# Two-layer hybrid encoder: convolution, attention and pooling mixer, then gated FFN

A Trainium2 kernel in Tile, and a series of changes to it. Each change is traced through the code, then its result is given.

Each layer is a list of `Job`s cut into groups of two 128-row weight tiles. SyncE loads a group into `rawp`, ScalarE (VectorE for group 0) rounds it into the high half of an `hl` tile, VectorE subtracts to get the low half, and TensorE runs three matmuls per tile for each of two row blocks, the second trailing the first by `LAG` steps except near the start of the first segment and the end of each. A step loop emits this stream and ends each step with `run_tasks`, which advances generator tasks for convolution, pooling and attention heads; `tr_free` lets at most one of the tasks that ask it transpose per step. The framework inserts the semaphores and hands out pool slots, while `tc.manual_schedule()` keeps the emitted order. PSUM is split among `acc0`, `acc1`, `trp`, `scp` and `pop`.

## The inputs

The reference program's inputs, by name, type and shape:

~~~text
x: float32 [1, 256, 2048]
w_in: float32 [2, 2048, 4608]
conv_w: float32 [2, 31, 512]
conv_b: float32 [2, 512]
conv_ln_g: float32 [2, 512]
conv_ln_b: float32 [2, 512]
pool_w: float32 [2, 4, 128, 128]
pool_scale: float32 [2, 512]
g_mix: float32 [2, 2048]
w_out: float32 [2, 2048, 2048]
g_pre_mix: float32 [2, 2048]
g_post_mix: float32 [2, 2048]
g_pre_ffn: float32 [2, 2048]
g_post_ffn: float32 [2, 2048]
w_gate: float32 [2, 2048, 5632]
w_up: float32 [2, 2048, 5632]
w_down: float32 [2, 5632, 2048]
~~~

## The kernel

This version passes the check below.

~~~python
from contextlib import ExitStack
import concourse.bass as bass
import concourse.tile as tile
from concourse import mybir
from concourse._compat import with_exitstack
F32 = mybir.dt.float32
F32R = mybir.dt.float32r
AF = mybir.ActivationFunctionType
ALU = mybir.AluOpType
AX = mybir.AxisListType
P = 128
S = 256
NT = S // P
D = 2048
KD = D // P
DEPTH = 2
C_A = 512
C_B = 1024
HALF_B = C_B // 2
HD = 64
ROT = 16
NHH = HALF_B // HD
FFN = 5632
CW = 31
CPAD = CW // 2
EPS = 1e-6
NB = 512
WIN_POOL = (2, 4, 8, 16)
LAG = 4
LEAD = 2
AHEAD = 3
RING = 8
RAW = 4
WARM = 2
@with_exitstack
def hybrid_encoder_kernel(
    ctx: ExitStack,
    tc: tile.TileContext,
    x, w_in, conv_w, conv_b, conv_ln_g, conv_ln_b, pool_w, pool_scale, g_mix,
    w_out, g_pre_mix, g_post_mix, g_pre_ffn, g_post_ffn, w_gate, w_up, w_down,
    c_ident, c_mask, c_rope, c_pool, out,
):
    nc = tc.nc
    ctx.enter_context(tc.manual_schedule())
    cst = ctx.enter_context(tc.tile_pool(name="cst", bufs=1))
    xp = ctx.enter_context(tc.tile_pool(name="xp", bufs=1))
    s4 = ctx.enter_context(tc.tile_pool(name="s4", bufs=23))
    s2 = ctx.enter_context(tc.tile_pool(name="s2", bufs=6))
    sm = ctx.enter_context(tc.tile_pool(name="sm", bufs=3))
    rawp = ctx.enter_context(tc.tile_pool(name="rawp", bufs=RAW))
    hlp = ctx.enter_context(tc.tile_pool(name="hlp", bufs=RING))
    acc0 = ctx.enter_context(tc.tile_pool(name="acc0", bufs=2, space=bass.MemoryType.PSUM))
    acc1 = ctx.enter_context(tc.tile_pool(name="acc1", bufs=2, space=bass.MemoryType.PSUM))
    trp = ctx.enter_context(tc.tile_pool(name="trp", bufs=2, space=bass.MemoryType.PSUM))
    scp = ctx.enter_context(tc.tile_pool(name="scp", bufs=1, space=bass.MemoryType.PSUM))
    pop = ctx.enter_context(tc.tile_pool(name="pop", bufs=1, space=bass.MemoryType.PSUM))
    accp = (acc0, acc1)
    class Job:
        def __init__(self, w, c0, kts, stat, done):
            self.w, self.c0, self.kts, self.stat, self.done = w, c0, kts, stat, done
            self.ps = [None, None]
    groups = []
    segments = []
    def add_jobs(jobs):
        for job in jobs:
            n = len(job.kts)
            for i in range(0, n, 2):
                groups.append((job, i))
    raw_t = {}
    hl_t = {}
    ptr = {"dma": 0, "prep": 0}
    def emit_dma(g):
        job, i = groups[g]
        k0 = job.kts[i][0]
        assert job.kts[i + 1][0] == k0 + 1
        t = rawp.tile([P, 2, NB], F32, tag="raw", name="raw")
        nc.sync.dma_start(
            t,
            job.w[k0 * P : (k0 + 2) * P, job.c0 : job.c0 + NB].rearrange(
                "(k p) n -> p k n", p=P
            ),
        )
        raw_t[g] = t
    def emit_prep(g):
        raw = raw_t.pop(g)
        hl = hlp.tile([P, 2, 2, NB], F32R, tag="hl", name="hl")
        if g == 0:
            nc.vector.tensor_copy(hl[:, 0], raw)
        else:
            nc.scalar.activation(hl[:, 0], raw, AF.Copy)
        hl_t[g] = hl
        lows.append((raw, hl))
    lows = []
    def flush_low():
        while lows:
            raw, hl = lows.pop(0)
            nc.vector.tensor_tensor(hl[:, 1], raw, hl[:, 0].bitcast(F32), ALU.subtract)
    def pump(limit, tail, low=True):
        pump_high(limit, tail)
        if low:
            flush_low()
    def pump_high(limit, tail):
        while ptr["prep"] < min(limit, len(groups)) and ptr["prep"] < tail + RING:
            while ptr["dma"] < min(ptr["prep"] + RAW, len(groups)):
                emit_dma(ptr["dma"])
                ptr["dma"] += 1
            emit_prep(ptr["prep"])
            ptr["prep"] += 1
    def emit_mm(g, t):
        job, i = groups[g]
        n = len(job.kts)
        if i == 0:
            job.ps[t] = accp[t].tile([P, NB], F32, tag=f"acc{t}", name=f"acc{t}")
        ps = job.ps[t]
        hl = hl_t[g]
        for j in range(2):
            xh, xl = job.stat(t, job.kts[i + j][1])
            first = i + j == 0
            last = i + j == n - 1
            nc.tensor.matmul(ps, xh, hl[:, 0, j], start=first, stop=False)
            nc.tensor.matmul(ps, xh, hl[:, 1, j], start=False, stop=False)
            nc.tensor.matmul(ps, xl, hl[:, 0, j], start=False, stop=last)
        if t == 1:
            hl_t.pop(g)
        if i + 2 >= n:
            job.ps[t] = None
            job.done(t, ps)
    tasks = []
    clock = {"step": 0}
    def spawn(gen, delay=0):
        tasks.append([clock["step"] + delay, gen])
    def run_tasks():
        i = 0
        while i < len(tasks):
            due, gen = tasks[i]
            if due <= clock["step"]:
                try:
                    w = next(gen)
                    tasks[i][0] = clock["step"] + (w or 1)
                except StopIteration:
                    tasks.pop(i)
                    continue
            i += 1
        clock["step"] += 1
    used = {}
    def tr_free():
        k = clock["step"]
        if used.get(k):
            return False
        used[k] = True
        return True
    def rsqrt_sum(ss, cols, name):
        part = None
        for c in range(cols - 1):
            new = sm.tile([P, 1], F32, tag="part", name="part")
            if part is None:
                nc.gpsimd.tensor_scalar(new, ss[:, c : c + 1], EPS, None, ALU.add)
            else:
                nc.gpsimd.tensor_scalar(new, ss[:, c : c + 1], part, None, ALU.add)
            part = new
        ms = sm.tile([P, 1], F32, tag="ms", name="ms")
        nc.gpsimd.tensor_scalar(
            ms, ss[:, cols - 1 : cols], EPS if part is None else part, None, ALU.add
        )
        rs = sm.tile([P, 1], F32, tag=name, name=name)
        nc.gpsimd.tensor_tensor(rs, ms, half_neg, ALU.pow)
        return rs
    def sumsq(dst, src, n):
        junk = sm.tile([P, NB], mybir.dt.bfloat16, tag="scratch", name="junk", bufs=1)
        nc.scalar.activation(junk, src, AF.Square, scale=n ** -0.5, accum_out=dst)
    def transpose4(srcs, dst, gcol):
        pst = trp.tile([P, 4, P], F32, tag="tr", name="tr")
        for j in range(4):
            nc.tensor.transpose(pst[:, j], srcs[j], ident)
        if gcol is None:
            nc.scalar.activation(dst[:, 0], pst, AF.Copy)
            nc.vector.tensor_tensor(dst[:, 1], pst, dst[:, 0].bitcast(F32), ALU.subtract)
        else:
            for j in range(4):
                g = gT[:, gcol + j : gcol + j + 1]
                nc.scalar.activation(dst[:, 0, j], pst[:, j], AF.Copy, scale=g)
            for j in range(4):
                g = gT[:, gcol + j : gcol + j + 1]
                nc.vector.scalar_tensor_tensor(
                    dst[:, 1, j], pst[:, j], g, dst[:, 0, j].bitcast(F32),
                    ALU.mult, ALU.subtract,
                )
    def blocks4(ap):
        return [ap[:, j * P : (j + 1) * P] for j in range(4)]
    def hl_tile(name):
        return s4.tile([P, 2, 4, P], F32R, tag="s4", name=name)
    def buf4(name, shape=(P, NT, NB)):
        return s4.tile(list(shape), F32, tag="s4", name=name)
    xT = {}
    yT = {}
    yB = {}
    fT = {}
    rs_in = {}
    def stat_of(store):
        def stat(t, k):
            tl = store[t, k // 4]
            return tl[:, 0, k % 4], tl[:, 1, k % 4]
        return stat
    def xT_first(t, b):
        d = hl_tile("xT")
        transpose4(blocks4(xt[t, b]), d, 4 * b)
        xT[t, b] = d
    outs = {}
    oss = {}
    gpost = {}
    def load_gain(src, l, dst):
        for h in range(2):
            g = s4.tile([P, 2, NB], F32, tag="s4", name="gain")
            nc.sync.dma_start(
                g, src[l, h * 1024 : (h + 1) * 1024].rearrange("(a n) -> a n", a=2)
                .partition_broadcast(P)
            )
            dst[h] = g
    def out_chunk_final(t, n):
        o = outs[n][:, t]
        if n == 0:
            oss[t] = sm.tile([P, 4], F32, tag=f"oss{t}", name="oss")
        sumsq(oss[t][:, n : n + 1], o, D)
        gain = gpost[n // 2][:, n % 2]
        if n < 2 + (t == 0):
            nc.gpsimd.tensor_tensor(o, o, gain, ALU.mult)
            scaled[t, n] = o
        elif n == 2:
            scaled[t, n] = o
        else:
            og = s2.tile([P, NB], F32, tag="s2", name="og")
            nc.vector.tensor_tensor(og, o, gain, ALU.mult)
            scaled[t, n] = og
    scaled = {}
    rs_post = {}
    def residual_scale(t):
        rs_post[t] = rsqrt_sum(oss[t], 4, f"rsp{t}")
    def late_gain():
        o = scaled[1, 2]
        nc.vector.tensor_tensor(o, o, gpost[1][:, 0], ALU.mult)
    def x_update(t, n):
        nc.vector.scalar_tensor_tensor(
            xt[t, n], scaled[t, n], rs_post[t], xt[t, n], ALU.mult, ALU.add
        )
    def x_store(t, n):
        nc.sync.dma_start(
            out[0, t * P : (t + 1) * P, n * NB : (n + 1) * NB], xt[t, n]
        )
    def xT_next(t, n, gcol):
        d = hl_tile("xT")
        transpose4(blocks4(xt[t, n]), d, gcol + 4 * n)
        xT[t, n] = d
    ssx = {}
    def pre_sumsq(t, ns):
        if 0 in ns:
            ssx[t] = sm.tile([P, 4], F32, tag="ssx", name="ssx")
        for n in ns:
            sumsq(ssx[t][:, n : n + 1], xt[t, n], D)
    def pre_scale(t):
        ss = ssx[t]
        rs_in[t] = rsqrt_sum(ss, 4, f"rsin{t}")
    def mixer_jobs(l):
        st = {}
        bc = {}
        def load_layer():
            st["base"] = clock["step"] - 8
            pq = s4.tile([P, 2, NB], F32, tag="s4", name="pq")
            psc = pq[:, 0]
            nc.sync.dma_start(psc, pool_scale[l].partition_broadcast(P))
            pw = pq[:, 1].rearrange("p (g d) -> p g d", g=4)
            nc.sync.dma_start(pw, pool_w[l].rearrange("g c d -> c g d"))
            bc.update(psc=psc, pw=pw, pm=[])
            yield 3
            for t in range(NT):
                m = s4.tile([P, 4, S], F32, tag="s4", name="pm")
                nc.sync.dma_start(m, c_pool[:, t * P : (t + 1) * P].rearrange("g p s -> p g s"))
                bc["pm"].append(m)
                yield 4
            yield 8
            lnp = s4.tile([P, 2, NB], F32, tag="s4", name="lnp")
            nc.sync.dma_start(lnp[:, 0], conv_ln_g[l].partition_broadcast(P))
            nc.sync.dma_start(lnp[:, 1], conv_ln_b[l].partition_broadcast(P))
            bc["lnp"] = lnp
        def gate_done(t, ps):
            if t == 0:
                st["sig"] = buf4("sig")
            nc.scalar.activation(st["sig"][:, t], ps, AF.Sigmoid, scale=rs_in[t])
        def a_done(t, ps):
            if t == 0:
                st["h"] = buf4("h")
                st["hT"] = buf4("hT", (P, 4, S))
            nc.vector.scalar_tensor_tensor(
                st["h"][:, t], ps, rs_in[t], st["sig"][:, t], ALU.mult, ALU.mult
            )
            spawn(a_transpose(t), 2)
        def a_transpose(t):
            pst = trp.tile([P, 4, P], F32, tag="tr", name="tr")
            for j in range(4):
                nc.tensor.transpose(pst[:, j], st["h"][:, t, j * P : (j + 1) * P], ident)
            nc.scalar.activation(
                st["hT"][:, :, t * P : (t + 1) * P], pst, AF.Copy
            )
            if t == NT - 1:
                spawn(conv_task(), 1)
            return
            yield
        def conv_task():
            acc = buf4("cacc", (P, 4, S))
            n = 0
            for k in [CPAD] + [k for k in range(CW) if k != CPAD]:
                lo, hi = max(0, CPAD - k), min(S, S + CPAD - k)
                for c in range(4):
                    w = cwT[:, c, l * CW + k : l * CW + k + 1]
                    src = st["hT"][:, c, lo + k - CPAD : hi + k - CPAD]
                    if k == CPAD:
                        b = gT[:, G_CB + l * 4 + c : G_CB + l * 4 + c + 1]
                        nc.vector.tensor_scalar(acc[:, c], src, w, b, ALU.mult, ALU.add)
                    else:
                        nc.vector.scalar_tensor_tensor(
                            acc[:, c, lo:hi], src, w, acc[:, c, lo:hi], ALU.mult, ALU.add
                        )
                    n += 1
                    if n % 7 in (0, 3):
                        yield
            yA = buf4("yA")
            st["yA"] = yA
            for t in range(NT):
                yield 2
                pst = trp.tile([P, 4, P], F32, tag="tr", name="tr")
                for c in range(4):
                    nc.tensor.transpose(pst[:, c], acc[:, c, t * P : (t + 1) * P], ident)
                yield
                bs = sm.tile([P, 6], F32, tag="bs", name="bs")
                nc.vector.bn_stats(bs, pst.rearrange("p a b -> p (a b)"))
                mv = sm.tile([P, 2], F32, tag="mv", name="mv")
                nc.vector.bn_aggr(mv, bs)
                ve = sm.tile([P, 1], F32, tag="ve", name="ve")
                nc.gpsimd.tensor_scalar(ve, mv[:, 1:2], EPS, None, ALU.add)
                rstd = sm.tile([P, 1], F32, tag="rstd", name="rstd")
                nc.gpsimd.tensor_tensor(rstd, ve, half_neg, ALU.pow)
                yield
                y = yA[:, t]
                nc.vector.tensor_scalar(
                    y, pst.rearrange("p a b -> p (a b)"), mv[:, 0:1], rstd,
                    ALU.subtract, ALU.mult,
                )
                nc.vector.tensor_tensor(y, y, bc["lnp"][:, 0], ALU.mult)
                nc.vector.tensor_tensor(y, y, bc["lnp"][:, 1], ALU.add)
            yield 1
            for t in range(NT):
                nc.scalar.activation(yA[:, t], yA[:, t], AF.Silu)
            for t in range(NT):
                y = yA[:, t]
                ss = sm.tile([P, 1], F32, tag="ssA", name="ssA")
                sumsq(ss, y, C_A)
                rs = rsqrt_sum(ss, 1, "rsA")
                yield
                nc.scalar.activation(y, y, AF.Copy, scale=rs)
                yield
                while not tr_free():
                    yield
                d = hl_tile("yTA")
                transpose4(blocks4(y), d, G_MX + l * KD)
                yT[t, 0] = d
        def pool_done(t, ps):
            if t == 0:
                st["u"] = buf4("u")
            nc.scalar.activation(st["u"][:, t], ps, AF.Copy, scale=rs_in[t])
            if t == NT - 1:
                spawn(pool_task(), 2)
        def pool_task():
            pT = buf4("pT", (P, 4, S))
            for hf in range(2):
                pst = trp.tile([P, 2, S], F32, tag="tr", name="tr")
                for gi in range(2):
                    g = 2 * hf + gi
                    for t in range(NT):
                        nc.tensor.matmul(
                            pst[:, gi], st["u"][:, t, g * P : (g + 1) * P],
                            bc["pm"][t][:, g], start=t == 0, stop=t == NT - 1,
                        )
                nc.scalar.activation(pT[:, 2 * hf : 2 * hf + 2], pst, AF.Copy)
                yield
            yC = buf4("yC")
            yield
            for t in range(NT):
                pst = trp.tile([P, 4, P], F32, tag="tr", name="tr")
                for g in range(4):
                    nc.tensor.matmul(
                        pst[:, g], pT[:, g, t * P : (t + 1) * P], bc["pw"][:, g],
                        start=True, stop=True,
                    )
                y = yC[:, t]
                nc.vector.tensor_tensor(
                    y, pst.rearrange("p a b -> p (a b)"), bc["psc"], ALU.mult
                )
                ss = sm.tile([P, 1], F32, tag="ssC", name="ssC")
                sumsq(ss, y, C_A)
                rs = rsqrt_sum(ss, 1, "rsC")
                yield 2
                nc.scalar.activation(y, y, AF.Copy, scale=rs)
                yield
            while clock["step"] < st["base"] + 62:
                yield
            for t in range(NT):
                while not tr_free():
                    yield
                d = hl_tile("yTC")
                transpose4(blocks4(yC[:, t]), d, G_MX + l * KD + 12)
                yT[t, 3] = d
                yield
        def qk_done(which, hf):
            def done(t, ps):
                if t == 0:
                    st[which, hf] = buf4(which)
                    st[which + "T", hf] = [
                        s4.tile([P, 4, S], F32R, tag="s4", name=which + "T") for _ in range(2)
                    ]
                z = st[which, hf][:, t]
                nc.scalar.activation(z, ps, AF.Copy, scale=rs_in[t])
                zr = z.rearrange("p (h e) -> p h e", e=HD)[:, :, :ROT]
                pr = ps.rearrange("p (h e) -> p h e", e=HD)[:, :, :ROT]
                tab = sm.tile([P, 2, NHH, ROT], F32, tag="scratch", name="rtmp", bufs=1)
                for c in range(2):
                    cb = rope[:, t, c].unsqueeze(1).to_broadcast([P, NHH, ROT])
                    nc.vector.scalar_tensor_tensor(
                        tab[:, c], pr, rs_in[t], cb, ALU.mult, ALU.mult
                    )
                hr = ROT // 2
                nc.vector.tensor_tensor(
                    zr[:, :, :hr], tab[:, 0, :, :hr], tab[:, 1, :, hr:], ALU.subtract
                )
                nc.vector.tensor_tensor(
                    zr[:, :, hr:], tab[:, 0, :, hr:], tab[:, 1, :, :hr], ALU.add
                )
                used[clock["step"] + 3] = True
                spawn(qk_transpose(which, hf, t), 3)
            return done
        def qk_transpose(which, hf, t):
            pst = trp.tile([P, 4, P], F32, tag="tr", name="tr")
            for j in range(4):
                nc.tensor.transpose(
                    pst[:, j], st[which, hf][:, t, j * P : (j + 1) * P], ident
                )
            hi, lo = (a[:, :, t * P : (t + 1) * P] for a in st[which + "T", hf])
            nc.scalar.activation(hi, pst, AF.Copy)
            nc.vector.tensor_tensor(lo, pst, hi.bitcast(F32), ALU.subtract)
            return
            yield
        def v_done(hf):
            def done(t, ps):
                if t == 0:
                    st["v", hf] = [
                        s4.tile([P, NT, NB], F32R, tag="s4", name="v") for _ in range(2)
                    ]
                hi, lo = (a[:, t] for a in st["v", hf])
                nc.scalar.activation(hi, ps, AF.Copy, scale=rs_in[t])
                nc.vector.scalar_tensor_tensor(
                    lo, ps, rs_in[t], hi.bitcast(F32), ALU.mult, ALU.subtract
                )
            return done
        def head_task(hf, h):
            qT, kT, v = st["qT", hf], st["kT", hf], st["v", hf]
            pr, r0 = h // 2, (h % 2) * HD
            sc = scp.tile([P, NT, S], F32, tag="sc", name="sc")
            pt = s2.tile([P, NT, S], F32, tag="s2", name="pt")
            mx = sm.tile([P, NT], F32, tag="mx", name="mx")
            den = sm.tile([P, NT], F32, tag="den", name="den")
            for t in range(NT):
                for i, (a, b) in enumerate(((0, 0), (0, 1), (1, 0))):
                    nc.tensor.matmul(
                        sc[:, t], qT[a][r0 : r0 + HD, pr, t * P : (t + 1) * P],
                        kT[b][r0 : r0 + HD, pr], start=i == 0, stop=i == 2,
                    )
            for t in range(NT):
                nc.vector.tensor_tensor_reduce(
                    pt[:, t], sc[:, t], mask[:, (1 - t) * P : (1 - t) * P + S], 1.0, -3.0e38, ALU.add, ALU.max,
                    accum_out=mx[:, t : t + 1],
                )
            nmx = sm.tile([P, NT], F32, tag="nmx", name="nmx")
            nc.gpsimd.tensor_scalar(nmx, mx, -(HD ** -0.5), None, ALU.mult)
            yield
            for t in range(NT):
                nc.scalar.activation(
                    pt[:, t], pt[:, t], AF.Exp, bias=nmx[:, t : t + 1], scale=HD ** -0.5,
                    accum_out=den[:, t : t + 1],
                )
            yield
            rden = sm.tile([P, NT], F32, tag="rden", name="rden")
            nc.vector.reciprocal(rden, den)
            for t in range(NT):
                nc.vector.tensor_scalar(pt[:, t], pt[:, t], rden[:, t : t + 1], None, ALU.mult)
            yield 2
            while not tr_free():
                yield
            pst = trp.tile([P, NT, S], F32, tag="tr", name="tr")
            for kt in range(NT):
                for t in range(NT):
                    nc.tensor.transpose(
                        pst[:, kt, t * P : (t + 1) * P], pt[:, t, kt * P : (kt + 1) * P], ident
                    )
            pT = [s2.tile([P, NT, S], F32R, tag="s2", name="pT") for _ in range(2)]
            nc.scalar.activation(pT[0], pst, AF.Copy)
            nc.vector.tensor_tensor(pT[1], pst, pT[0].bitcast(F32), ALU.subtract)
            yield 2
            if h % 2 == 0:
                st["po", hf] = pop.tile([P, 2, S], F32, tag="po", name="po")
            po = st["po", hf]
            n = 0
            for kt in range(NT):
                for a, b in ((0, 0), (0, 1), (1, 0)):
                    nc.tensor.matmul(
                        po[:, h % 2], v[a][:, kt, pr * P : (pr + 1) * P], pT[b][:, kt],
                        start=n == 0, stop=n == 5,
                    )
                    n += 1
            if h % 2 == 0:
                return
            if pr == 0:
                yB[hf] = [s4.tile([P, 4, S], F32R, tag="s4", name="yB") for _ in range(2)]
            hi, lo = yB[hf]
            col = G_MX + l * KD + 4 + 4 * hf + pr
            sq = sq_acc
            if (hf, pr) != (0, 0):
                sq = s2.tile([P, S], F32, tag="s2", name="sq")
            rows = [slice(e * HD, (e + 1) * HD) for e in range(2)]
            for e, r in enumerate(rows):
                nc.scalar.activation(
                    hi[r, pr], po[r, e], AF.Copy, scale=gT[r, col : col + 1]
                )
            for e, r in enumerate(rows):
                nc.scalar.activation(sq[r], po[r, e], AF.Square)
            for e, r in enumerate(rows):
                nc.vector.scalar_tensor_tensor(
                    lo[r, pr], po[r, e], gT[r, col : col + 1], hi[r, pr].bitcast(F32),
                    ALU.mult, ALU.subtract,
                )
            if sq is not sq_acc:
                nc.gpsimd.tensor_tensor(sq_acc, sq_acc, sq, ALU.add)
            if hf == 1 and pr == 3:
                yield 2
                ssb = scp.tile([P, NT], F32, tag="sc", name="ssb")
                for t in range(NT):
                    nc.tensor.matmul(
                        ssb[:, t : t + 1], sq_acc[:, t * P : (t + 1) * P], ones,
                        start=True, stop=True,
                    )
                ms = sm.tile([P, NT], F32, tag="msb", name="msb")
                nc.vector.tensor_scalar(ms, ssb, 1.0 / C_B, EPS, ALU.mult, ALU.add)
                rs = sm.tile([P, NT], F32, tag="rsb", name="rsb")
                nc.gpsimd.tensor_tensor(
                    rs, ms, half_neg.to_broadcast([P, NT]), ALU.pow
                )
                for t in range(NT):
                    rs_b[t] = rs[:, t : t + 1]
        rs_b = {}
        def attn_task(hf, pace):
            for h in range(NHH):
                spawn(head_task(hf, h))
                yield pace[h % len(pace)]
        def v_last(hf, pace):
            base = v_done(hf)
            def done(t, ps):
                base(t, ps)
                if t == NT - 1:
                    spawn(attn_task(hf, pace), 1)
            return done
        def k_last(hf, pace):
            base = qk_done("k", hf)
            def done(t, ps):
                base(t, ps)
                if t == NT - 1:
                    spawn(attn_task(hf, pace), 5)
            return done
        kin = [(k, k) for k in range(KD)]
        sx = stat_of(xT)
        q0, k0, v0, p0 = 1024, 2048, 3072, 4096
        wl = w_in[l]
        jobs = [
            Job(wl, C_A, kin, sx, gate_done),
            Job(wl, 0, kin, sx, a_done),
            Job(wl, p0, kin, sx, pool_done),
            Job(wl, q0, kin, sx, qk_done("q", 0)),
            Job(wl, k0, kin, sx, qk_done("k", 0)),
            Job(wl, v0, kin, sx, v_last(0, (2,))),
            Job(wl, q0 + HALF_B, kin, sx, qk_done("q", 1)),
            Job(wl, k0 + HALF_B, kin, sx, k_last(1, (1, 2))),
            Job(wl, v0 + HALF_B, kin, sx, v_done(1)),
        ]
        def sy(t, k):
            if 4 <= k < 12:
                hi, lo = (a[:, k % 4, t * P : (t + 1) * P] for a in yB[k // 4 - 1])
                return hi, lo
            tl = yT[t, k // 4]
            return tl[:, 0, k % 4], tl[:, 1, k % 4]
        def ac_done(n):
            def done(t, ps):
                if t == 0:
                    outs[n] = buf4("out")
                nc.scalar.activation(outs[n][:, t], ps, AF.Copy)
            return done
        def b_done(n):
            def done(t, ps):
                o = outs[n][:, t]
                nc.vector.scalar_tensor_tensor(o, ps, rs_b[t], o, ALU.mult, ALU.add)
                out_chunk_final(t, n)
            return done
        ac = [(k, k) for k in (12, 13, 14, 15, 0, 1, 2, 3)]
        bb = [(k, k) for k in range(4, 12)]
        for n in range(4):
            jobs.append(Job(w_out[l], n * NB, ac, sy, ac_done(n)))
        for n in range(4):
            jobs.append(Job(w_out[l], n * NB, bb, sy, b_done(n)))
        return jobs, load_layer
    def ffn_jobs(l):
        sx = stat_of(xT)
        kin = [(k, k) for k in range(KD)]
        sg = {}
        jobs = []
        parts = ((0, 1, 2, 3), (4, 5, 6, 7), (8, 9, 10))
        def gate_done(t, ps):
            sg[t] = s2.tile([P, NB], F32, tag="s2", name="sg")
            nc.scalar.activation(sg[t], ps, AF.Silu, scale=rs_in[t])
        def up_done(c):
            def done(t, ps):
                f = sg.pop(t)
                nc.vector.scalar_tensor_tensor(f, ps, rs_in[t], f, ALU.mult, ALU.mult)
                def tr():
                    d = hl_tile("fT")
                    transpose4(blocks4(f), d, None)
                    fT[t, c] = d
                    return
                    yield
                spawn(tr(), 1)
            return done
        def stat_f(c0):
            def stat(t, k):
                tl = fT[t, c0 + k // 4]
                return tl[:, 0, k % 4], tl[:, 1, k % 4]
            return stat
        def down_done(pi, n):
            def done(t, ps):
                if pi == 0 and t == 0:
                    outs[n] = buf4("out")
                o = outs[n][:, t]
                if pi == 0:
                    nc.scalar.activation(o, ps, AF.Copy)
                else:
                    nc.vector.tensor_tensor(o, ps, o, ALU.add)
                if pi == len(parts) - 1:
                    out_chunk_final(t, n)
            return done
        for pi, cs in enumerate(parts):
            for c in cs:
                jobs.append(Job(w_gate[l], c * NB, kin, sx, gate_done))
                jobs.append(Job(w_up[l], c * NB, kin, sx, up_done(c)))
            kts = [(cs[0] * 4 + k, k) for k in range(4 * len(cs))]
            for n in range(4):
                jobs.append(Job(w_down[l], n * NB, kts, stat_f(cs[0]), down_done(pi, n)))
        return jobs
    G_MX, G_CB = KD, KD + DEPTH * KD
    G_FF = G_CB + DEPTH * 4
    G_PM = G_FF + DEPTH * KD
    NG = G_PM + (DEPTH - 1) * KD
    seg_info = []
    for l in range(DEPTH):
        jobs, load_layer = mixer_jobs(l)
        a = len(groups)
        add_jobs(jobs)
        seg_info.append((a, len(groups), load_layer, (g_post_mix, l), G_FF + l * KD))
        a = len(groups)
        add_jobs(ffn_jobs(l))
        nxt = G_PM + l * KD if l + 1 < DEPTH else None
        seg_info.append((a, len(groups), None, (g_post_ffn, l), nxt))
    warm = s2.tile([P, NB], F32, tag="s2", name="warm")
    nc.vector.memset(warm, 0.0)
    one3 = cst.tile([P, 3], F32, name="one3")
    tbl, half_neg, ones = (one3[:, i : i + 1] for i in range(3))
    nc.gpsimd.memset(tbl, 0.0)
    nc.scalar.activation(tbl, tbl, AF.Sigmoid)
    wps = scp.tile([P, NB], F32, tag="sc", name="wps")
    for i in range(WARM):
        nc.tensor.matmul(wps, warm[:, :P], warm, start=True, stop=True)
    nc.gpsimd.memset(half_neg, -0.5)
    nc.gpsimd.memset(ones, 1.0)
    sq_acc = cst.tile([P, S], F32, name="sq_acc")
    xt = {}
    for t in range(NT):
        for n in range(4):
            xt[t, n] = xp.tile([P, NB], F32, tag=f"x{t}{n}", name=f"x{t}{n}")
    def load_x(t, n):
        nc.sync.dma_start(
            xt[t, n], x[0, t * P : (t + 1) * P, n * NB : (n + 1) * NB]
        )
    ident = cst.tile([P, P], F32, name="ident")
    g0row = s2.tile([P, P], F32, tag="s2", name="g0row")
    nc.sync.dma_start(ident, c_ident)
    nc.scalar.dma_start(g0row[:KD], g_pre_mix[0].rearrange("(k p) -> k p", p=P))
    for n in range(4):
        for t in range(NT):
            load_x(t, n)
            g = 2 * n + t
            if g < RAW:
                emit_dma(g)
    ptr["dma"] = RAW
    gT = cst.tile([P, NG], F32, name="gT")
    cwT = cst.tile([P, 4, DEPTH * CW], F32, name="cwT")
    mask = cst.tile([P, 3 * P], F32, name="mask")
    rope = cst.tile([P, NT, 2, ROT], F32, name="rope")
    def setup_gains():
        pst = trp.tile([P, 4, P], F32, tag="tr", name="tr")
        nc.tensor.transpose(pst[:, 0, :KD], g0row[:KD], ident[:KD, :KD])
        nc.vector.tensor_copy(gT[:, :KD], pst[:, 0, :KD])
    rows = {}
    def load_setup():
        grow = s2.tile([P, P], F32, tag="s2", name="grow")
        cwrow = s2.tile([P, C_A], F32, tag="s2", name="cwrow")
        nc.sync.dma_start(grow[: DEPTH * KD], g_mix.rearrange("l (k p) -> (l k) p", p=P))
        nc.sync.dma_start(
            grow[DEPTH * KD : DEPTH * (KD + 4)], conv_b.rearrange("l (k p) -> (l k) p", p=P)
        )
        r = DEPTH * (KD + 4)
        nc.sync.dma_start(
            grow[r : r + DEPTH * KD], g_pre_ffn.rearrange("l (k p) -> (l k) p", p=P)
        )
        r += DEPTH * KD
        nc.sync.dma_start(
            grow[r : NG - KD], g_pre_mix[1:].rearrange("l (k p) -> (l k) p", p=P)
        )
        nc.sync.dma_start(cwrow[: DEPTH * CW], conv_w.rearrange("l k c -> (l k) c"))
        nc.sync.dma_start(rope, c_rope.rearrange("(t p) c r -> p t c r", p=P))
        nc.sync.dma_start(mask, c_mask)
        rows.update(grow=grow, cwrow=cwrow)
    def setup_rest():
        grow = rows["grow"]
        m = NG - KD
        pst = trp.tile([P, 4, P], F32, tag="tr", name="tr")
        nc.tensor.transpose(pst[:, 0, :m], grow[:m], ident[:m, :m])
        nc.vector.tensor_copy(gT[:, KD:NG], pst[:, 0, :m])
    def setup_conv():
        cwrow = rows["cwrow"]
        pst = trp.tile([P, 4, P], F32, tag="tr", name="tr")
        n = DEPTH * CW
        for c in range(4):
            nc.tensor.transpose(pst[:, c, :n], cwrow[:n, c * P : (c + 1) * P], ident[:n, :n])
        nc.vector.tensor_copy(cwT, pst[:, :, :n])
    setup_gains()
    def trailing(s, n, first_seg):
        if s >= n:
            return s - LEAD - LAG
        if s >= n - LEAD:
            return n - LEAD - LAG - 1
        if first_seg:
            return s - (1 if s < 12 else LAG)
        return s - LAG
    col = None
    for si, (g0, g1, load_layer, post, pre) in enumerate(seg_info):
        n = g1 - g0
        first_seg = si == 0
        last_seg = si == len(seg_info) - 1
        p1 = g0
        end = n + LEAD + LAG
        if first_seg:
            pump(g0 + 1, g0)
            xT_first(0, 0)
            xT_first(1, 0)
            pump(g0 + 2, g0)
        for s in range(end):
            t0 = g0 + s
            t1 = g0 + trailing(s, n, first_seg)
            if 7 <= s < n - 1:
                pump(t0 + 1 + AHEAD, p1)
            if s == n - 22:
                load_gain(*post, gpost)
            if not last_seg:
                if s == end - 1:
                    pump(g1 + 5, p1, low=False)
            if not first_seg and s in (3, 5, 7, 9):
                xT_next(1, (s - 3) // 2, col)
            if s < n:
                emit_mm(t0, 0)
            if s == n - 1:
                residual_scale(0)
            while p1 < g1 and p1 <= t1:
                emit_mm(p1, 1)
                p1 += 1
            if not last_seg and s == n + 2:
                xT_next(0, 0, pre)
                xT_next(0, 1, pre)
            if last_seg:
                if s == n - 1:
                    for c in range(4):
                        x_update(0, c)
                        x_store(0, c)
                if s == end - 1:
                    late_gain()
                    residual_scale(1)
                    for c in range(4):
                        x_update(1, c)
                        x_store(1, c)
            else:
                if s == n - 1:
                    pump(g1 + 2, p1)
                    x_update(0, 0)
                    x_update(0, 1)
                if s == n:
                    x_update(0, 2)
                    nc.scalar.activation(tbl, tbl, AF.Sigmoid if si % 2 else AF.Silu)
                    pump(g1 + 3, p1)
                if s == n + 1:
                    x_update(0, 3)
                if s == n + 2:
                    pump(g1 + 4, p1)
                if s == end - 1:
                    residual_scale(1)
            if first_seg:
                if s < 6:
                    xT_first(s % 2, s // 2 + 1)
                    pump(t0 + 3, p1)
                if s == 6:
                    pump(t0 + 4, p1)
                if s == 1:
                    load_setup()
                if s == 8:
                    setup_rest()
                if s == 10:
                    setup_conv()
                if s == 6:
                    pre_sumsq(0, range(4))
                    pre_scale(0)
                if s == 7:
                    pre_sumsq(1, range(4))
                    pre_scale(1)
            else:
                if s == 0:
                    flush_low()
                    x_update(1, 0)
                if s in (0, 2):
                    xT_next(0, 2 + s // 2, col)
                if s == 5:
                    late_gain()
                if s in (4, 6, 8):
                    x_update(1, s // 2 - 1)
                if s < 7:
                    pump(t0 + 1 + AHEAD, p1)
                if s < 4:
                    pre_sumsq(0, (s,))
                if s == 3:
                    pre_scale(0)
                if s in (5, 6, 8, 9):
                    pre_sumsq(1, (s - 5 - s // 8,))
                if s == 9:
                    pre_scale(1)
            if load_layer is not None and s == 8:
                spawn(load_layer())
            run_tasks()
        col = pre
    assert not tasks
_INS = ["x", "w_in", "conv_w", "conv_b", "conv_ln_g", "conv_ln_b", "pool_w", "pool_scale",
        "g_mix", "w_out", "g_pre_mix", "g_post_mix", "g_pre_ffn", "g_post_ffn", "w_gate",
        "w_up", "w_down"]
_OUTS = [((1, 256, 2048), "float32")]
def _constants():
    import numpy as np
    ident = np.eye(P, dtype=np.float32)
    pos = np.arange(S)
    d = np.arange(-P, S)[None, :] - np.arange(P)[:, None]
    cnt = (np.abs(d) <= 64).astype(np.int64) + (d % 4 == 0) + (d % 16 == 0)
    mask = np.where(cnt > 0, 8.0 * np.log(np.maximum(cnt, 1)), -1e30).astype(np.float32)
    half = ROT // 2
    inv = np.float32(500000.0) ** (-np.arange(0, ROT, 2, dtype=np.float32) / np.float32(ROT))
    ang = (pos.astype(np.float32)[:, None] * inv.astype(np.float32)[None, :]).astype(np.float32)
    rope = np.zeros((S, 2, ROT), np.float32)
    for i, f in enumerate((np.cos, np.sin)):
        rope[:, i, :half] = f(ang)
        rope[:, i, half:] = f(ang)
    pool = np.zeros((4, S, S), np.float32)
    for g, win in enumerate(WIN_POOL):
        for q in range(S):
            lo, hi = max(q - win // 2, 0), min(q + win - win // 2, S)
            pool[g, lo:hi, q] = 1.0 / (hi - lo)
            pool[g, q, q] -= 1.0
    return {"c_ident": ident, "c_mask": mask, "c_rope": rope, "c_pool": pool}
def kernel(**inputs):
    import numpy as _np
    import concourse.bacc as _bacc
    import concourse.tile as _tile
    from concourse import mybir as _mybir
    from concourse.bass_utils import run_bass_kernel_spmd as _run
    nc = _bacc.Bacc("TRN2", target_bir_lowering=False, num_devices=1)
    arrays, args = {}, []
    feeds = [(name, inputs[name]) for name in _INS] + list(_constants().items())
    for name, value in feeds:
        a = _np.ascontiguousarray(value)
        arrays[f"in_{name}_dram"] = a
        args.append(nc.dram_tensor(f"in_{name}_dram", a.shape, _mybir.dt.from_np(a.dtype), kind="ExternalInput").ap())
    for i, (shape, dtype) in enumerate(_OUTS):
        dt = _mybir.dt.from_np(_np.dtype(dtype))
        args.append(nc.dram_tensor(f"out_{i}_dram", shape, dt, kind="ExternalOutput").ap())
    with _tile.TileContext(nc) as tc:
        hybrid_encoder_kernel(tc, *args)
    r = _run(nc, [arrays], core_ids=[0])
    return r.results[0]["out_0_dram"]
~~~

## The check

Each version is built for the chip and then run in the instruction-level simulator with its race detector on. The run must end, and the outputs must be finite and agree with the reference within bounds. A version can fail by a data race (a PSUM bank conflict among them), a semaphore race, a deadlock, NaN or inf, wrong values, a read of memory that it has not written, or a refusal by the build. The simulator fills memory that was never written with NaN and refuses most reads of bytes that still belong to an earlier tile. Tile gives a tile its slot at its first write; tiles of one tag take their slots in the order in which the code first writes them, while other ready work may be reordered; a deadlock over slots is found when the kernel is built.

## Change 1, to the kernel above

~~~diff
--- before.py
+++ after.py
@@ -538,7 +538,7 @@
             if sq is not sq_acc:
                 nc.gpsimd.tensor_tensor(sq_acc, sq_acc, sq, ALU.add)
             if hf == 1 and pr == 3:
-                yield 2
+                yield
                 ssb = scp.tile([P, NT], F32, tag="sc", name="ssb")
                 for t in range(NT):
                     nc.tensor.matmul(
~~~

This change shortens the wait before the final `ssb` matmuls in `head_task` from two steps to one, so the sum of `sq_acc` is emitted one step sooner. Two things are to be checked: whether `sq_acc` holds every head pair's squares when the `ssb` matmuls read it, and whether the single `sc` slot of `scp` is released by the last head's scores before `ssb` is first written.

Eight head pairs contribute to `sq_acc` in a layer. Pair `(0, 0)` fills its two row halves with `AF.Square`, and the other seven go through `nc.gpsimd.tensor_tensor(sq_acc, sq_acc, sq, ALU.add)`. `attn_task` spawns heads in order, `run_tasks` walks its list in order, and `tr_free` serves one head per step, so no head passes an earlier one. The last head emits its own add before its `yield`. All eight contributions therefore precede the `ssb` matmuls in the code, and the tracked write-then-read dependence makes the matmuls wait. The length of the `yield` never carried that order.

`scp` has one slot. The last head starts at step 82, and its two `tensor_tensor_reduce` calls, emitted in that step, are the only readers of its `sc`. `ssb` is first written at step 89, and no other `sc` tile comes between. The release needs that head's score matmuls and those two reads, and none of them depends on `ssb`.

`rs_b` is filled in step 89, and `b_done` first looks it up in step 91, so the key exists.

Verdict: it passes the check.

Result: the version passed the check.

## Change 2, to the kernel above

~~~diff
--- before.py
+++ after.py
@@ -53,7 +53,7 @@
     acc1 = ctx.enter_context(tc.tile_pool(name="acc1", bufs=2, space=bass.MemoryType.PSUM))
     trp = ctx.enter_context(tc.tile_pool(name="trp", bufs=2, space=bass.MemoryType.PSUM))
     scp = ctx.enter_context(tc.tile_pool(name="scp", bufs=1, space=bass.MemoryType.PSUM))
-    pop = ctx.enter_context(tc.tile_pool(name="pop", bufs=1, space=bass.MemoryType.PSUM))
+    pop = ctx.enter_context(tc.tile_pool(name="pop", bufs=2, space=bass.MemoryType.PSUM))
     accp = (acc0, acc1)
     class Job:
         def __init__(self, w, c0, kts, stat, done):
@@ -159,9 +159,11 @@
                 nc.gpsimd.tensor_scalar(new, ss[:, c : c + 1], part, None, ALU.add)
             part = new
         ms = sm.tile([P, 1], F32, tag="ms", name="ms")
-        nc.gpsimd.tensor_scalar(
-            ms, ss[:, cols - 1 : cols], EPS if part is None else part, None, ALU.add
-        )
+        last = ss[:, cols - 1 : cols]
+        if part is None:
+            nc.gpsimd.tensor_scalar(ms, last, EPS, None, ALU.add)
+        else:
+            nc.scalar.activation(ms, last, AF.Identity, bias=part)
         rs = sm.tile([P, 1], F32, tag=name, name=name)
         nc.gpsimd.tensor_tensor(rs, ms, half_neg, ALU.pow)
         return rs
~~~

This change gives the `pop` pool a second buffer and moves the last addition of `rsqrt_sum` from GpSimd to a ScalarE `AF.Identity` activation whenever `part` exists. Two things are to be checked: whether `ms` still holds the full sum plus `EPS` when the `ALU.pow` reads it, and whether the buffers of `acc0`, `acc1`, `trp`, `scp` and `pop` together fit the PSUM banks.

In `rsqrt_sum` with `cols` 4, the loop adds `EPS` to column 0 and then adds columns 1 and 2, each to the previous `part`. The new `nc.scalar.activation(ms, last, AF.Identity, bias=part)` computes column 3 plus `part`. With `cols` 1 the GpSimd branch adds `EPS` directly. The `ALU.pow` reads `ms` through a tracked dependence, on ScalarE in one branch and on GpSimd in the other, so it sees the full sum plus `EPS` in both branches.

PSUM has 8 banks of 2 KiB per partition, as the Trainium skill (PSUM page) states. An `acc0` or `acc1` tile is `[P, NB]` fp32, which is 2 KiB, and each pool has `bufs=2`: 4 banks. `trp` holds two `[P, 4, P]` tiles: 2 banks. `scp` holds one `[P, NT, S]` tile: 1 bank. That makes 7 and leaves 1.

`pop` holds `[P, 2, S]` fp32 tiles, also 2 KiB each. With `bufs=2` it asks for 4 KiB, or 2 banks, and the total is 9 of 8. The pool `pop` cannot be placed, and the build refuses the kernel.

Verdict: the build refuses it.

Result: the version was refused by the build.

~~~text
ValueError: Not enough space for pool "pop" with 4 kb per partition, max_allocated=0 in MemoryType.PSUM. There was 1 banks left
  Pool allocated at kernel.py:56
  line 903, in kernel: hybrid_encoder_kernel(tc, *args)
~~~

## Change 3, on top of change 1

~~~diff
--- before.py
+++ after.py
@@ -31,7 +31,7 @@
 AHEAD = 3
 RING = 8
 RAW = 4
-WARM = 2
+WARM = 3
 @with_exitstack
 def hybrid_encoder_kernel(
     ctx: ExitStack,
@@ -159,9 +159,11 @@
                 nc.gpsimd.tensor_scalar(new, ss[:, c : c + 1], part, None, ALU.add)
             part = new
         ms = sm.tile([P, 1], F32, tag="ms", name="ms")
-        nc.gpsimd.tensor_scalar(
-            ms, ss[:, cols - 1 : cols], EPS if part is None else part, None, ALU.add
-        )
+        last = ss[:, cols - 1 : cols]
+        if part is None:
+            nc.gpsimd.tensor_scalar(ms, last, EPS, None, ALU.add)
+        else:
+            nc.scalar.activation(ms, last, AF.Identity, bias=part)
         rs = sm.tile([P, 1], F32, tag=name, name=name)
         nc.gpsimd.tensor_tensor(rs, ms, half_neg, ALU.pow)
         return rs
@@ -451,15 +453,19 @@
             def done(t, ps):
                 if t == 0:
                     st["v", hf] = [
-                        s4.tile([P, NT, NB], F32R, tag="s4", name="v") for _ in range(2)
+                        s4.tile([P, NHH, 2, HD], F32R, tag="s4", name="v") for _ in range(NT)
                     ]
-                hi, lo = (a[:, t] for a in st["v", hf])
-                nc.scalar.activation(hi, ps, AF.Copy, scale=rs_in[t])
-                nc.vector.scalar_tensor_tensor(
-                    lo, ps, rs_in[t], hi.bitcast(F32), ALU.mult, ALU.subtract
-                )
+                v = st["v", hf][t].rearrange("p (g e) c d -> p g e c d", e=2)
+                pv = ps.rearrange("p (g e d) -> p g e d", e=2, d=HD)
+                for e in range(2):
+                    hi, lo = v[:, :, e, e], v[:, :, e, 1 - e]
+                    nc.scalar.activation(hi, pv[:, :, e], AF.Copy, scale=rs_in[t])
+                    nc.vector.scalar_tensor_tensor(
+                        lo, pv[:, :, e], rs_in[t], hi.bitcast(F32), ALU.mult, ALU.subtract
+                    )
             return done
         def head_task(hf, h):
+            gap = 2 - hf
             qT, kT, v = st["qT", hf], st["kT", hf], st["v", hf]
             pr, r0 = h // 2, (h % 2) * HD
             sc = scp.tile([P, NT, S], F32, tag="sc", name="sc")
@@ -490,7 +496,7 @@
             nc.vector.reciprocal(rden, den)
             for t in range(NT):
                 nc.vector.tensor_scalar(pt[:, t], pt[:, t], rden[:, t : t + 1], None, ALU.mult)
-            yield 2
+            yield gap
             while not tr_free():
                 yield
             pst = trp.tile([P, NT, S], F32, tag="tr", name="tr")
@@ -502,39 +508,42 @@
             pT = [s2.tile([P, NT, S], F32R, tag="s2", name="pT") for _ in range(2)]
             nc.scalar.activation(pT[0], pst, AF.Copy)
             nc.vector.tensor_tensor(pT[1], pst, pT[0].bitcast(F32), ALU.subtract)
-            yield 2
+            yield gap
             if h % 2 == 0:
                 st["po", hf] = pop.tile([P, 2, S], F32, tag="po", name="po")
-            po = st["po", hf]
+            po = st["po", hf][:, h % 2]
             n = 0
             for kt in range(NT):
-                for a, b in ((0, 0), (0, 1), (1, 0)):
+                vv = v[kt][:, h].rearrange("p c d -> p (c d)")
+                for b in range(2):
                     nc.tensor.matmul(
-                        po[:, h % 2], v[a][:, kt, pr * P : (pr + 1) * P], pT[b][:, kt],
-                        start=n == 0, stop=n == 5,
+                        po, vv, pT[b][:, kt], start=n == 0, stop=n == 3,
                     )
                     n += 1
+            yield
+            e = h % 2
+            r, r2 = slice(e * HD, (e + 1) * HD), slice((1 - e) * HD, (2 - e) * HD)
+            if e == 0:
+                st["yv", hf] = pt
+            yv = st["yv", hf]
+            nc.scalar.activation(yv[r, 1], po[r2], AF.Copy)
+            nc.vector.tensor_tensor(yv[r, 0], po[r], yv[r, 1], ALU.add)
             if h % 2 == 0:
                 return
+            yield
             if pr == 0:
                 yB[hf] = [s4.tile([P, 4, S], F32R, tag="s4", name="yB") for _ in range(2)]
             hi, lo = yB[hf]
             col = G_MX + l * KD + 4 + 4 * hf + pr
             sq = sq_acc
             if (hf, pr) != (0, 0):
-                sq = s2.tile([P, S], F32, tag="s2", name="sq")
-            rows = [slice(e * HD, (e + 1) * HD) for e in range(2)]
-            for e, r in enumerate(rows):
-                nc.scalar.activation(
-                    hi[r, pr], po[r, e], AF.Copy, scale=gT[r, col : col + 1]
-                )
-            for e, r in enumerate(rows):
-                nc.scalar.activation(sq[r], po[r, e], AF.Square)
-            for e, r in enumerate(rows):
-                nc.vector.scalar_tensor_tensor(
-                    lo[r, pr], po[r, e], gT[r, col : col + 1], hi[r, pr].bitcast(F32),
-                    ALU.mult, ALU.subtract,
-                )
+                sq = yv[:, 1]
+            y, g = yv[:, 0], gT[:, col : col + 1]
+            nc.scalar.activation(hi[:, pr], y, AF.Copy, scale=g)
+            nc.scalar.activation(sq, y, AF.Square)
+            nc.vector.scalar_tensor_tensor(
+                lo[:, pr], y, g, hi[:, pr].bitcast(F32), ALU.mult, ALU.subtract
+            )
             if sq is not sq_acc:
                 nc.gpsimd.tensor_tensor(sq_acc, sq_acc, sq, ALU.add)
             if hf == 1 and pr == 3:
@@ -570,7 +579,7 @@
             def done(t, ps):
                 base(t, ps)
                 if t == NT - 1:
-                    spawn(attn_task(hf, pace), 5)
+                    spawn(attn_task(hf, pace), 4)
             return done
         kin = [(k, k) for k in range(KD)]
         sx = stat_of(xT)
@@ -814,6 +823,8 @@
                 if s == end - 1:
                     residual_scale(1)
             if first_seg:
+                if s == 0:
+                    xT_first(1, 0)
                 if s < 6:
                     xT_first(s % 2, s // 2 + 1)
                     pump(t0 + 3, p1)
@@ -837,10 +848,10 @@
                     x_update(1, 0)
                 if s in (0, 2):
                     xT_next(0, 2 + s // 2, col)
-                if s == 5:
+                if s == 4:
                     late_gain()
-                if s in (4, 6, 8):
-                    x_update(1, s // 2 - 1)
+                if s in (3, 5, 7):
+                    x_update(1, s // 2)
                 if s < 7:
                     pump(t0 + 1 + AHEAD, p1)
                 if s < 4:
~~~

This change packs each head's high and low `v` side by side, sums the two halves of `po` into the even head's `pt`, kept as `yv`, and shifts several emission steps. Two things are to be checked: whether the six `s2` slots can always be released while `pt` lives on as `yv`, and whether both tiles of `st["v", hf]` are written before the `po` matmuls read them.

In the first mixer segment the `hf == 0` heads start at steps 52, 54, up to 66, with `gap` 2. `qk_done` reserves steps 58, 62 and 66 and `pool_task` takes 63 and 64, so head 3 transposes at 65 and head 4 at 67. Head 3's `po` matmuls free its `pT` pair at 67. The six `s2` slots then hold `pt` of heads 2, 4, 5, 6, 7 and head 4's `pT[0]`.

Head 4's VectorE write of `pT[1]` needs a seventh. Head 2's `pt` lives as `yv` until head 3's `ALU.add` and its final reads, emitted at 68 and 69 behind that write; the Trainium skill (PSUM page) calls VectorE's queue strict FIFO. The same add holds `pop`'s only slot, so head 4's `po` matmul stops TensorE at 69, ahead of the transposes that would free the `pt` of heads 5 and 7; head 6's is kept as `yv` and waits for head 7. Head 4's `pt` and `pT[0]` need that matmul too. The circle closes.

Both `v` tiles hold: for `hf == 1` the second is emitted in step 75 before `run_tasks`, which emits the first `po` matmul. The deadlock is over `s2`.

Verdict: it deadlocks.

Result: the version deadlocked.

~~~text
DeadlockException: Deadlock detected!
Tile pT_2098 (needed by I-2100, InstTensorTensor from kernel.py::510) is waiting for a slot of tag 's2' of pool 's2' (bufs=6); all of that tag's slots are held by pT_2097, pt_1619, pt_1782, pt_1857, pt_1969, pt_2051.
Tile raw_2148 (needed by I-2149, InstDMACopy from kernel.py::77) is waiting for a slot of tag 'raw' (without tag= or offset=, a tile's tag is its name) of pool 'rawp' (bufs=4); all of that tag's slots are held by raw_1982, raw_2013, raw_2064, raw_2103.
Tile po_2170 (needed by I-2171, InstMatmult from kernel.py::519) is waiting for a slot of tag 'po' (without tag= or offset=, a tile's tag is its name) of pool 'pop' (bufs=1); all of that tag's slots are held by po_1840.
If the tiles on a line above must be live at the same time, raise bufs= for their tag or give some of them another tag.
[cut]
~~~

## Change 4, on top of change 1

This one passes the check and is taken as given; later changes start from it.

~~~diff
--- before.py
+++ after.py
@@ -168,8 +168,8 @@
     def sumsq(dst, src, n):
         junk = sm.tile([P, NB], mybir.dt.bfloat16, tag="scratch", name="junk", bufs=1)
         nc.scalar.activation(junk, src, AF.Square, scale=n ** -0.5, accum_out=dst)
-    def transpose4(srcs, dst, gcol):
-        pst = trp.tile([P, 4, P], F32, tag="tr", name="tr")
+    def transpose4(srcs, dst, gcol, pool=trp, tag="tr"):
+        pst = pool.tile([P, 4, P], F32, tag=tag, name="tr")
         for j in range(4):
             nc.tensor.transpose(pst[:, j], srcs[j], ident)
         if gcol is None:
@@ -248,7 +248,8 @@
         )
     def xT_next(t, n, gcol):
         d = hl_tile("xT")
-        transpose4(blocks4(xt[t, n]), d, gcol + 4 * n)
+        where = {(1, 0): (scp, "sc"), (1, 1): (pop, "po")}.get((t, n), (trp, "tr"))
+        transpose4(blocks4(xt[t, n]), d, gcol + 4 * n, *where)
         xT[t, n] = d
     ssx = {}
     def pre_sumsq(t, ns):
@@ -570,7 +571,7 @@
             def done(t, ps):
                 base(t, ps)
                 if t == NT - 1:
-                    spawn(attn_task(hf, pace), 5)
+                    spawn(attn_task(hf, pace), 4)
             return done
         kin = [(k, k) for k in range(KD)]
         sx = stat_of(xT)
@@ -814,6 +815,8 @@
                 if s == end - 1:
                     residual_scale(1)
             if first_seg:
+                if s == 0:
+                    xT_first(1, 0)
                 if s < 6:
                     xT_first(s % 2, s // 2 + 1)
                     pump(t0 + 3, p1)
@@ -837,10 +840,10 @@
                     x_update(1, 0)
                 if s in (0, 2):
                     xT_next(0, 2 + s // 2, col)
-                if s == 5:
+                if s == 4:
                     late_gain()
-                if s in (4, 6, 8):
-                    x_update(1, s // 2 - 1)
+                if s in (3, 5, 7):
+                    x_update(1, s // 2)
                 if s < 7:
                     pump(t0 + 1 + AHEAD, p1)
                 if s < 4:
~~~

## Change 5, on top of change 4

~~~diff
--- before.py
+++ after.py
@@ -31,7 +31,7 @@
 AHEAD = 3
 RING = 8
 RAW = 4
-WARM = 2
+WARM = 3
 @with_exitstack
 def hybrid_encoder_kernel(
     ctx: ExitStack,
@@ -53,7 +53,7 @@
     acc1 = ctx.enter_context(tc.tile_pool(name="acc1", bufs=2, space=bass.MemoryType.PSUM))
     trp = ctx.enter_context(tc.tile_pool(name="trp", bufs=2, space=bass.MemoryType.PSUM))
     scp = ctx.enter_context(tc.tile_pool(name="scp", bufs=1, space=bass.MemoryType.PSUM))
-    pop = ctx.enter_context(tc.tile_pool(name="pop", bufs=1, space=bass.MemoryType.PSUM))
+    pop = ctx.enter_context(tc.tile_pool(name="pop", bufs=2, space=bass.MemoryType.PSUM))
     accp = (acc0, acc1)
     class Job:
         def __init__(self, w, c0, kts, stat, done):
@@ -159,9 +159,11 @@
                 nc.gpsimd.tensor_scalar(new, ss[:, c : c + 1], part, None, ALU.add)
             part = new
         ms = sm.tile([P, 1], F32, tag="ms", name="ms")
-        nc.gpsimd.tensor_scalar(
-            ms, ss[:, cols - 1 : cols], EPS if part is None else part, None, ALU.add
-        )
+        last = ss[:, cols - 1 : cols]
+        if part is None:
+            nc.gpsimd.tensor_scalar(ms, last, EPS, None, ALU.add)
+        else:
+            nc.scalar.activation(ms, last, AF.Identity, bias=part)
         rs = sm.tile([P, 1], F32, tag=name, name=name)
         nc.gpsimd.tensor_tensor(rs, ms, half_neg, ALU.pow)
         return rs
@@ -248,7 +250,7 @@
         )
     def xT_next(t, n, gcol):
         d = hl_tile("xT")
-        where = {(1, 0): (scp, "sc"), (1, 1): (pop, "po")}.get((t, n), (trp, "tr"))
+        where = {(1, 0): (scp, "sc")}.get((t, n), (trp, "tr"))
         transpose4(blocks4(xt[t, n]), d, gcol + 4 * n, *where)
         xT[t, n] = d
     ssx = {}
@@ -452,15 +454,19 @@
             def done(t, ps):
                 if t == 0:
                     st["v", hf] = [
-                        s4.tile([P, NT, NB], F32R, tag="s4", name="v") for _ in range(2)
+                        s4.tile([P, NHH, 2, HD], F32R, tag="s4", name="v") for _ in range(NT)
                     ]
-                hi, lo = (a[:, t] for a in st["v", hf])
-                nc.scalar.activation(hi, ps, AF.Copy, scale=rs_in[t])
-                nc.vector.scalar_tensor_tensor(
-                    lo, ps, rs_in[t], hi.bitcast(F32), ALU.mult, ALU.subtract
-                )
+                v = st["v", hf][t].rearrange("p (g e) c d -> p g e c d", e=2)
+                pv = ps.rearrange("p (g e d) -> p g e d", e=2, d=HD)
+                for e in range(2):
+                    hi, lo = v[:, :, e, e], v[:, :, e, 1 - e]
+                    nc.scalar.activation(hi, pv[:, :, e], AF.Copy, scale=rs_in[t])
+                    nc.vector.scalar_tensor_tensor(
+                        lo, pv[:, :, e], rs_in[t], hi.bitcast(F32), ALU.mult, ALU.subtract
+                    )
             return done
         def head_task(hf, h):
+            gap = 1 if hf == 1 and h >= NHH - 2 else 2
             qT, kT, v = st["qT", hf], st["kT", hf], st["v", hf]
             pr, r0 = h // 2, (h % 2) * HD
             sc = scp.tile([P, NT, S], F32, tag="sc", name="sc")
@@ -491,7 +497,7 @@
             nc.vector.reciprocal(rden, den)
             for t in range(NT):
                 nc.vector.tensor_scalar(pt[:, t], pt[:, t], rden[:, t : t + 1], None, ALU.mult)
-            yield 2
+            yield gap
             while not tr_free():
                 yield
             pst = trp.tile([P, NT, S], F32, tag="tr", name="tr")
@@ -503,20 +509,27 @@
             pT = [s2.tile([P, NT, S], F32R, tag="s2", name="pT") for _ in range(2)]
             nc.scalar.activation(pT[0], pst, AF.Copy)
             nc.vector.tensor_tensor(pT[1], pst, pT[0].bitcast(F32), ALU.subtract)
-            yield 2
-            if h % 2 == 0:
-                st["po", hf] = pop.tile([P, 2, S], F32, tag="po", name="po")
-            po = st["po", hf]
+            yield gap
+            po = pop.tile([P, S], F32, tag="po", name="po")
             n = 0
             for kt in range(NT):
-                for a, b in ((0, 0), (0, 1), (1, 0)):
+                vv = v[kt][:, h].rearrange("p c d -> p (c d)")
+                for b in range(2):
                     nc.tensor.matmul(
-                        po[:, h % 2], v[a][:, kt, pr * P : (pr + 1) * P], pT[b][:, kt],
-                        start=n == 0, stop=n == 5,
+                        po, vv, pT[b][:, kt], start=n == 0, stop=n == 3,
                     )
                     n += 1
+            yield
+            e = h % 2
+            r, r2 = slice(e * HD, (e + 1) * HD), slice((1 - e) * HD, (2 - e) * HD)
+            if e == 0:
+                st["yv", hf] = s2.tile([P, 2, S], F32, tag="s2", name="yv")
+            yv = st["yv", hf]
+            nc.scalar.activation(yv[r, 1], po[r2], AF.Copy)
+            nc.vector.tensor_tensor(yv[r, 0], po[r], yv[r, 1], ALU.add)
             if h % 2 == 0:
                 return
+            yield
             if pr == 0:
                 yB[hf] = [s4.tile([P, 4, S], F32R, tag="s4", name="yB") for _ in range(2)]
             hi, lo = yB[hf]
@@ -524,18 +537,12 @@
             sq = sq_acc
             if (hf, pr) != (0, 0):
                 sq = s2.tile([P, S], F32, tag="s2", name="sq")
-            rows = [slice(e * HD, (e + 1) * HD) for e in range(2)]
-            for e, r in enumerate(rows):
-                nc.scalar.activation(
-                    hi[r, pr], po[r, e], AF.Copy, scale=gT[r, col : col + 1]
-                )
-            for e, r in enumerate(rows):
-                nc.scalar.activation(sq[r], po[r, e], AF.Square)
-            for e, r in enumerate(rows):
-                nc.vector.scalar_tensor_tensor(
-                    lo[r, pr], po[r, e], gT[r, col : col + 1], hi[r, pr].bitcast(F32),
-                    ALU.mult, ALU.subtract,
-                )
+            y, g = yv[:, 0], gT[:, col : col + 1]
+            nc.scalar.activation(hi[:, pr], y, AF.Copy, scale=g)
+            nc.scalar.activation(sq, y, AF.Square)
+            nc.vector.scalar_tensor_tensor(
+                lo[:, pr], y, g, hi[:, pr].bitcast(F32), ALU.mult, ALU.subtract
+            )
             if sq is not sq_acc:
                 nc.gpsimd.tensor_tensor(sq_acc, sq_acc, sq, ALU.add)
             if hf == 1 and pr == 3:
@@ -764,7 +771,6 @@
         if first_seg:
             pump(g0 + 1, g0)
             xT_first(0, 0)
-            xT_first(1, 0)
             pump(g0 + 2, g0)
         for s in range(end):
             t0 = g0 + s
~~~

This change packs `v` halves per head, gives each head its own `po` from a two-buffer `pop`, combines them in a new `yv` tile, and moves an addition in `rsqrt_sum` to ScalarE. Two things are to be checked: whether all PSUM pools together fit the available banks, and whether the six `s2` slots can serve `pt`, `pT`, `yv` and `sq` without a circular wait.

`acc0` and `acc1` keep two `[P, NB]` fp32 buffers each, 2 KiB apiece: 4 banks. `trp` has two buffers of 2 KiB: 2 banks. `scp` has one: 1 bank. The Trainium skill (PSUM page) gives 8 banks per partition, so one is left for `pop`.

The new `po = pop.tile([P, S], F32, tag="po", name="po")` needs only 1 KiB, since `S` is 256. A PSUM tile is padded to a whole bank, however, so halving the tile saves nothing. With `bufs=2` the pool asks for 2 banks, or 4 KiB, and the total is 9 of 8. The pool `pop` does not fit.

For `s2`, `yv` and `sq` are tiles of their own, so each `pt` ends at its own head's transposes. Slots of that tag are handed out during scheduling, which happens on leaving `TileContext`. The pools sit on the kernel's `ExitStack` and close when `hybrid_encoder_kernel` returns, before that scheduling begins. No wait over `s2` is ever reached, because the build refuses the kernel over PSUM space first.

Verdict: the build refuses it.

Result: the version was refused by the build.

~~~text
ValueError: Not enough space for pool "pop" with 4 kb per partition, max_allocated=0 in MemoryType.PSUM. There was 1 banks left
  Pool allocated at kernel.py:56
  line 910, in kernel: hybrid_encoder_kernel(tc, *args)
~~~

## Change 6, on top of change 4

~~~diff
--- before.py
+++ after.py
@@ -31,7 +31,7 @@
 AHEAD = 3
 RING = 8
 RAW = 4
-WARM = 2
+WARM = 3
 @with_exitstack
 def hybrid_encoder_kernel(
     ctx: ExitStack,
@@ -159,9 +159,11 @@
                 nc.gpsimd.tensor_scalar(new, ss[:, c : c + 1], part, None, ALU.add)
             part = new
         ms = sm.tile([P, 1], F32, tag="ms", name="ms")
-        nc.gpsimd.tensor_scalar(
-            ms, ss[:, cols - 1 : cols], EPS if part is None else part, None, ALU.add
-        )
+        last = ss[:, cols - 1 : cols]
+        if part is None:
+            nc.gpsimd.tensor_scalar(ms, last, EPS, None, ALU.add)
+        else:
+            nc.scalar.activation(ms, last, AF.Identity, bias=part)
         rs = sm.tile([P, 1], F32, tag=name, name=name)
         nc.gpsimd.tensor_tensor(rs, ms, half_neg, ALU.pow)
         return rs
@@ -452,15 +454,19 @@
             def done(t, ps):
                 if t == 0:
                     st["v", hf] = [
-                        s4.tile([P, NT, NB], F32R, tag="s4", name="v") for _ in range(2)
+                        s4.tile([P, NHH, 2, HD], F32R, tag="s4", name="v") for _ in range(NT)
                     ]
-                hi, lo = (a[:, t] for a in st["v", hf])
-                nc.scalar.activation(hi, ps, AF.Copy, scale=rs_in[t])
-                nc.vector.scalar_tensor_tensor(
-                    lo, ps, rs_in[t], hi.bitcast(F32), ALU.mult, ALU.subtract
-                )
+                v = st["v", hf][t].rearrange("p (g e) c d -> p g e c d", e=2)
+                pv = ps.rearrange("p (g e d) -> p g e d", e=2, d=HD)
+                for e in range(2):
+                    hi, lo = v[:, :, e, e], v[:, :, e, 1 - e]
+                    nc.scalar.activation(hi, pv[:, :, e], AF.Copy, scale=rs_in[t])
+                    nc.vector.scalar_tensor_tensor(
+                        lo, pv[:, :, e], rs_in[t], hi.bitcast(F32), ALU.mult, ALU.subtract
+                    )
             return done
         def head_task(hf, h):
+            gap = 2 - hf
             qT, kT, v = st["qT", hf], st["kT", hf], st["v", hf]
             pr, r0 = h // 2, (h % 2) * HD
             sc = scp.tile([P, NT, S], F32, tag="sc", name="sc")
@@ -491,7 +497,7 @@
             nc.vector.reciprocal(rden, den)
             for t in range(NT):
                 nc.vector.tensor_scalar(pt[:, t], pt[:, t], rden[:, t : t + 1], None, ALU.mult)
-            yield 2
+            yield gap
             while not tr_free():
                 yield
             pst = trp.tile([P, NT, S], F32, tag="tr", name="tr")
@@ -503,39 +509,42 @@
             pT = [s2.tile([P, NT, S], F32R, tag="s2", name="pT") for _ in range(2)]
             nc.scalar.activation(pT[0], pst, AF.Copy)
             nc.vector.tensor_tensor(pT[1], pst, pT[0].bitcast(F32), ALU.subtract)
-            yield 2
+            yield gap
             if h % 2 == 0:
                 st["po", hf] = pop.tile([P, 2, S], F32, tag="po", name="po")
-            po = st["po", hf]
+            po = st["po", hf][:, h % 2]
             n = 0
             for kt in range(NT):
-                for a, b in ((0, 0), (0, 1), (1, 0)):
+                vv = v[kt][:, h].rearrange("p c d -> p (c d)")
+                for b in range(2):
                     nc.tensor.matmul(
-                        po[:, h % 2], v[a][:, kt, pr * P : (pr + 1) * P], pT[b][:, kt],
-                        start=n == 0, stop=n == 5,
+                        po, vv, pT[b][:, kt], start=n == 0, stop=n == 3,
                     )
                     n += 1
+            yield
+            e = h % 2
+            r, r2 = slice(e * HD, (e + 1) * HD), slice((1 - e) * HD, (2 - e) * HD)
+            if e == 0:
+                st["yv", hf] = pt
+            yv = st["yv", hf]
+            nc.scalar.activation(yv[r, 1], po[r2], AF.Copy)
+            nc.vector.tensor_tensor(yv[r, 0], po[r], yv[r, 1], ALU.add)
             if h % 2 == 0:
                 return
+            yield
             if pr == 0:
                 yB[hf] = [s4.tile([P, 4, S], F32R, tag="s4", name="yB") for _ in range(2)]
             hi, lo = yB[hf]
             col = G_MX + l * KD + 4 + 4 * hf + pr
             sq = sq_acc
             if (hf, pr) != (0, 0):
-                sq = s2.tile([P, S], F32, tag="s2", name="sq")
-            rows = [slice(e * HD, (e + 1) * HD) for e in range(2)]
-            for e, r in enumerate(rows):
-                nc.scalar.activation(
-                    hi[r, pr], po[r, e], AF.Copy, scale=gT[r, col : col + 1]
-                )
-            for e, r in enumerate(rows):
-                nc.scalar.activation(sq[r], po[r, e], AF.Square)
-            for e, r in enumerate(rows):
-                nc.vector.scalar_tensor_tensor(
-                    lo[r, pr], po[r, e], gT[r, col : col + 1], hi[r, pr].bitcast(F32),
-                    ALU.mult, ALU.subtract,
-                )
+                sq = yv[:, 1]
+            y, g = yv[:, 0], gT[:, col : col + 1]
+            nc.scalar.activation(hi[:, pr], y, AF.Copy, scale=g)
+            nc.scalar.activation(sq, y, AF.Square)
+            nc.vector.scalar_tensor_tensor(
+                lo[:, pr], y, g, hi[:, pr].bitcast(F32), ALU.mult, ALU.subtract
+            )
             if sq is not sq_acc:
                 nc.gpsimd.tensor_tensor(sq_acc, sq_acc, sq, ALU.add)
             if hf == 1 and pr == 3:
@@ -764,7 +773,6 @@
         if first_seg:
             pump(g0 + 1, g0)
             xT_first(0, 0)
-            xT_first(1, 0)
             pump(g0 + 2, g0)
         for s in range(end):
             t0 = g0 + s
~~~

This change packs `v` halves per head, combines the two parts of `po` in the even head's `pt` as `yv`, shortens the second half's gaps, and drops the early `xT_first(1, 0)`. Two things are to be checked: whether `st["po", hf]` and `st["yv", hf]` still name the pair's own tiles when the odd head uses them, and whether `s2` slots free without a circular wait.

An even head replaces `st["po", hf]` at its `po` step and `st["yv", hf]` one step later; the odd head looks each up at the same points of its own run. `tr_free` serves one head per step in list order, and `gap` is constant within a half, so `po` steps strictly increase: 58, 61, 62, 67, 69 for heads 0 to 4 of `hf == 0`. Head 1 reads `st["yv", 0]` at 62 and head 2 replaces it at 63. Both names hold.

Those heads start two steps apart from 52. At step 67 head 4 transposes, and `s2` holds `pt` of heads 2, 4, 5, 6, 7 and head 4's `pT[0]`: six of six. VectorE stops at the write of `pT[1]`.

Head 2's `pt`, now `yv`, needs head 3's `ALU.add`, emitted at 68 behind that write on in-order VectorE. This add also keeps `pop`'s one slot, so head 4's `po` matmul blocks TensorE at 69. `conv_task` takes step 68, so head 5's transposes follow that matmul, and those of heads 6 and 7 come later. Head 4's two tiles await the same matmul. No slot frees, and the build deadlocks.

Verdict: it deadlocks.

Result: the version deadlocked.

~~~text
DeadlockException: Deadlock detected!
Tile pT_2084 (needed by I-2086, InstTensorTensor from kernel.py::511) is waiting for a slot of tag 's2' of pool 's2' (bufs=6); all of that tag's slots are held by pT_2083, pt_1605, pt_1768, pt_1843, pt_1955, pt_2037.
Tile raw_2134 (needed by I-2135, InstDMACopy from kernel.py::77) is waiting for a slot of tag 'raw' (without tag= or offset=, a tile's tag is its name) of pool 'rawp' (bufs=4); all of that tag's slots are held by raw_1968, raw_1999, raw_2050, raw_2089.
Tile po_2156 (needed by I-2157, InstMatmult from kernel.py::520) is waiting for a slot of tag 'po' (without tag= or offset=, a tile's tag is its name) of pool 'pop' (bufs=1); all of that tag's slots are held by po_1826.
If the tiles on a line above must be live at the same time, raise bufs= for their tag or give some of them another tag.
[cut]
~~~
